# A change to a kernel

A Trainium2 kernel in Tile. Each change is traced through the code before it is run; then its result is given, and at the end why.

## The inputs

From the reference program:

~~~python
D_MODEL = 1024
BATCH = 1
SEQ = 512
DEPTH = 2
HEAD_DIM = 64
N_SB_HEADS = 4
N_MOBA_HEADS = 4
N_MLA_HEADS = 4
N_NSA_HEADS = 4
N_MEM_HEADS = 4
MEM_LEN = 256
BRANCH_W = 4 * HEAD_DIM
N_BRANCHES = 5
Q_BLOCK = 128
MOBA_BLOCK = 256
MOBA_TOPK = 3
MLA_Q_RANK = 256
MLA_KV_RANK = 128
MLA_NOPE = 64
MLA_ROPE = 32
MLA_V = 64
ROPE_THETA = 10000.0
NSA_CMP_LEN = 32
NSA_CMP_STRIDE = 16
NSA_SEL_LEN = 64
NSA_TOPN = 16
NSA_WINDOW = 512
NSA_PHI_HIDDEN = 128
N_GROUPS = 4
EXPERTS_PER_GROUP = 4
N_EXPERTS = N_GROUPS * EXPERTS_PER_GROUP
D_EXPERT = 256
TOPK_IN_GROUP = 2
DEEPNORM_ALPHA = (2.0 * DEPTH) ** 0.25
DEEPNORM_BETA = (8.0 * DEPTH) ** -0.25
LN_EPS = 1e-5
RMS_EPS = 1e-6
NEG = -1e30
BIG = 1e30
IN_TOTAL = sum(IN_SIZES)
IN_SPLITS = tuple(int(c) for c in np.cumsum(IN_SIZES)[:-1])
kernel_name = 'hybrid_gated_sparse_mixers_hmoe'
~~~

The reference program's inputs, by name, type and shape:

~~~text
x: float32 [1, 512, 1024]
mem: float32 [1, 256, 1024]
w_in: float32 [2, 1024, 2860]
g_cq: float32 [2, 256]
g_ckv: float32 [2, 128]
w_uq: float32 [2, 256, 384]
w_ukv: float32 [2, 128, 512]
nsa_pe: float32 [2, 32, 64]
w_phi_k1: float32 [2, 2048, 128]
w_phi_k2: float32 [2, 128, 64]
w_phi_v1: float32 [2, 2048, 128]
w_phi_v2: float32 [2, 128, 64]
w_mem_kv: float32 [2, 1024, 512]
w_br: float32 [2, 5, 256, 1024]
w_gate: float32 [2, 5, 1024, 1024]
b_gate: float32 [2, 5, 1024]
w_out: float32 [2, 1024, 1024]
ln1_g: float32 [2, 1024]
ln1_b: float32 [2, 1024]
w_rg: float32 [2, 1024, 4]
b_rg: float32 [2, 4]
w_re: float32 [2, 4, 1024, 4]
b_re: float32 [2, 4, 4]
w_up: float32 [2, 16, 1024, 512]
w_down: float32 [2, 16, 256, 1024]
ln2_g: float32 [2, 1024]
ln2_b: float32 [2, 1024]
~~~

## The kernel

This version passes the check below. Parts that the changes do not touch are left out, as marked.

~~~python
import math
from contextlib import ExitStack
import numpy as np
import concourse.bass as bass
import concourse.tile as tile
from concourse import mybir
F32 = mybir.dt.float32
F32R = mybir.dt.float32r
BF16 = mybir.dt.bfloat16
I32 = mybir.dt.int32
U32 = mybir.dt.uint32
AF = mybir.ActivationFunctionType
ALU = mybir.AluOpType
AX = mybir.AxisListType
P = 128
D = 1024
S = 512
NT = 4
KT = 8
DEPTH = 2
MEM = 256
ALPHA = (2.0 * DEPTH) ** 0.25
LN_EPS = 1e-5
RMS_EPS = 1e-6
NCMP = 31
BIGN = 1e33
CAP = 112
NE = 16
DE = 256
SLOPES = [2.0 ** (-2.0 * (h + 1)) for h in range(4)]
def host_constants():
    p = np.arange(P, dtype=np.float64)[:, None]
    u = np.arange(S, dtype=np.float64)[None, :]
    dist = p + 384.0 - u
    c = {}
    c["strip"] = np.where(dist >= 0, dist, BIGN).astype(np.float32)
    cs = np.full((P, NT, 32), BIGN, np.float32)
    n = np.arange(NCMP, dtype=np.float64)[None, :]
    for i in range(NT):
        d = 128 * i + p - (16 * n + 31)
        cs[:, i, :NCMP] = np.where(d >= 0, d, BIGN)
    c["cstrip"] = cs
    half = 16
    freqs = np.power(np.float32(10000.0), -np.arange(half, dtype=np.float32) / np.float32(half)).astype(np.float32)
    ang = np.arange(S, dtype=np.float32)[None, :] * freqs[:, None]
    cos, sin = np.cos(ang).astype(np.float32), np.sin(ang).astype(np.float32)
    r = np.concatenate([cos, cos, -sin, sin], 0)
    c["rope"] = np.concatenate([r, r], 0)
    m = np.zeros((P, 2, P), np.float32)
    m[:, 0] = np.eye(P)
    m[:, 1] = np.triu(np.ones((P, P)), 1)
    q = np.arange(P)
    c["mask"] = np.where(np.arange(P + 1)[None, :] <= q[:, None], 0.0, -1e30).astype(np.float32)
    c["mats"] = m
    v = np.zeros((P, 48), np.float32)
    v[:, 0] = q >= 31
    v[:, 32:48] = np.arange(16, 0, -1) / 64.0
    v[:, 8:24] = float(CAP) * np.arange(16)
    v[:, 24:28] = SLOPES
    c["vec"] = v
    c["iota"] = np.tile(np.arange(CAP, dtype=np.float32), (P, 1))
    return c
class Trunk:
    def __init__(self, tc, A, C, out, dbg=None, upto=None):
        self.tc, self.nc, self.A, self.C, self.out = tc, tc.nc, A, C, out
        self.dbg, self.upto = dbg or {}, upto
        self.uid = 0
    def nm(self, s):
        self.uid += 1
        return f"{s}_{self.uid}"
    def dump(self, name, ap):
        if name in self.dbg:
            self.nc.sync.dma_start(self.dbg[name], ap)
    def sb(self, pool, shape, tag, dt=F32):
        return pool.tile(shape, dt, tag=tag, name=self.nm(tag))
    def ps(self, tag, shape=(P, 512)):
        return self.pp[tag].tile(list(shape), F32, tag=tag, name=self.nm(tag))
    def hi(self, out, in_, scale=None, eng="act"):
        nc = self.nc
        if eng == "act":
            if scale is None:
                nc.scalar.copy(out, in_)
            elif isinstance(scale, float):
                nc.scalar.activation(out, in_, AF.Copy, scale=scale)
            else:
                nc.scalar.activation(out, in_, AF.Copy, scale=scale)
        else:
            if scale is None:
                nc.vector.tensor_copy(out, in_)
            else:
                nc.vector.tensor_scalar(out, in_, scale, None, ALU.mult)
    def lo(self, out, in_, hi, scale=None, eng="dve"):
        nc = self.nc
        e = nc.vector if eng == "dve" else nc.gpsimd
        if scale is None:
            e.tensor_tensor(out, in_, hi.bitcast(F32), ALU.subtract)
        else:
            e.scalar_tensor_tensor(out, in_, scale, hi.bitcast(F32), ALU.mult, ALU.subtract)
    def mm(self, out, lhsT, rhs, start, stop):
        self.nc.tensor.matmul(out, lhsT, rhs, start=start, stop=stop)
    def mm3(self, out, ah, al, bh, bl, start, stop):
        self.mm(out, ah, bh, start, False)
        self.mm(out, ah, bl, False, False)
        self.mm(out, al, bh, False, stop)
    def tr(self, out, in_, k=P):
        self.nc.tensor.transpose(out, in_, self.ident[:k, :k])
    def load_w(self, src, shape, tag="rw", pool=None):
        t = self.sb(pool or self.wp, [P, 1024 if tag == "rw" else 256], tag)
        n = 1
        for x in shape:
            n *= x
        v = t[:, :n]
        if len(shape) == 2:
            v = v.rearrange("p (a b) -> p a b", a=shape[0])
        if src is not None:
            self.nc.sync.dma_start(v, src)
        return v
    def split_w(self, raw, tag="wh", eng="dve", pool=None):
        a, b = raw.shape[1:]
        n = a * b if tag == "bh" else 1024
        t = self.sb(pool or self.wp, [P, 2, n], tag, F32R)
        h, l = (t[:, i, : a * b].rearrange("p (a b) -> p a b", a=a) for i in range(2))
        self.hi(h, raw)
        self.lo(l, raw, h, eng=eng)
        return h, l
    def cols(self, w, c0, n):
        return w[:, c0 : c0 + n].rearrange("(k p) c -> p k c", p=P)
    def fm_tile(self, wh, wl, M=P, N=S, x=None, cut=1):
        o = self.ps("f")
        xh, xl = (self.xh, self.xl) if x is None else x
        for c in range(cut):
            n = slice(c * N // cut, (c + 1) * N // cut)
            for k in range(KT):
                for m, (a, b) in enumerate(((wh, xh), (wh, xl), (wl, xh))):
                    self.nc.tensor.matmul(o[:M, n], a[:, k, :M], b[:, k, n], start=c + k + m == 0, stop=k == KT - 1 and m == 2,
                                          skip_group_check=cut > 1)
        return o
    def fm_chunk(self, w, c0, use, n=2, cut=1):
        for j in range(n):
            h, l = self.split_w(self.load_w(self.cols(w, c0 + j * P, P), (KT, P)))
            use(j, self.fm_tile(h, l, cut=cut))
            yield
    def tm_chunk(self, w, c0, use, x=None, nt=NT, outer="k"):
# ... lines 144 to 146 left out
        def part(g, kk, t):
            if g not in hl:
                hl[g] = self.split_w(self.load_w(w[512 * g : 512 * g + 512, c0 : c0 + 256].rearrange("(k p) c -> p k c", p=P), (4, 256)))
            h, l = hl[g]
            k = 4 * g + kk
            sl = slice(t * P, (t + 1) * P)
            d = o[t // 2][:, 256 * (t % 2) : 256 * (t % 2) + 256]
            for m, (a, b) in enumerate(((xh, h), (xh, l), (xl, h))):
                self.nc.tensor.matmul(d, a[:, k, sl], b[:, kk, :], start=k == 0 and m == 0 and t % 2 == 0,
                                      stop=k == KT - 1 and m == 2, skip_group_check=True)
        its = [(g, kk) for g in range(2) for kk in range(4)]
        if outer == "k":
# ... lines 159 to 161 left out
        for t in range(nt):
# ... lines 163 to 166 left out
            yield
    H2 = (slice(0, 64), slice(64, 128))
    def q_stack(self, ps, rows, scale):
        q = self.sb(self.ap, [P, S], "qk", F32R)
        other = self.H2[rows.start == 0]
        self.hi(q[rows, :], ps[rows, :S], scale)
        self.lo(q[other, :], ps[rows, :S], q[rows, :], scale)
        return q
    def k_pair(self, ps, n=S):
        kh = [self.sb(self.ap, [P, S], "qk", F32R) for _ in range(2)]
        kl = self.sb(self.ap, [P, S], "qk", F32R)
        for r, k in zip(self.H2, kh):
            other = self.H2[r.start == 0]
            self.hi(k[r, :n], ps[r, :n])
            self.hi(k[other, :n], ps[r, :n])
            self.lo(kl[r, :n], ps[r, :n], k[r, :n])
        return [(kh[0], kl, self.H2[0]), (kh[1], kl, self.H2[1])]
    def v_split(self, ps, nh=4):
        v = self.sb(self.ap, [P, nh, P], "v", F32R)
        src = ps[:, : nh * 64].rearrange("p (h d) -> p h d", d=64)
        self.hi(v[:, :, 0:64], src)
        self.lo(v[:, :, 64:128], src, v[:, :, 0:64])
        return v
    def score_block(self, i, L, passes, strip, slope=1.0, gate=None, causal=False):
        nc = self.nc
        s = self.ps("s")
        sl = slice(i * P, (i + 1) * P)
        n = len(passes)
        for j, (qq, kk) in enumerate(passes):
            self.mm(s[:, :L], qq(sl), kk(slice(0, L)), j == 0, j == n - 1)
        if causal:
            nc.vector.tensor_tensor(s[:, sl], s[:, sl], self.mask[:, :P], ALU.subtract)
        e = self.sb(self.ap, [P, 516], "ne")
        st = self.sb(self.ap, [P, 4], "st")
# ... lines 201 to 214 left out
    def to_pt(self, e, nb, dst):
        t = self.ps("pt")
        for b in range(nb):
            self.tr(t[:, b * P : (b + 1) * P], e[:, b * P : (b + 1) * P])
        src = t[:, : nb * P].rearrange("p (b q) -> p b q", q=P)
        h, l = dst
        self.hi(h, src)
        self.lo(l, src, h)
    def pv_out(self, pv, o32, at):
        tmp = self.sb(self.ap, [P, S], "ot")
        self.nc.scalar.copy(tmp[0:64, :], pv[64:128, :S])
        self.nc.vector.tensor_tensor(o32[at, :], pv[0:64, :S], tmp[0:64, :], ALU.add)
    def o_split(self, o32):
        o = self.sb(self.gp, [P, 2, S], "oh", F32R)
        h, l = o[:, 0, :], o[:, 1, :]
        self.hi(h, o32)
        self.lo(l, o32, h)
        return h, l
    def o_tile(self):
        return self.sb(self.gp, [P, S], "oo")
    def pt_tiles(self):
        h = self.sb(self.ap, [P, 13 * P], "pth", F32R)
        l = self.sb(self.ap, [P, 13 * P], "ptl", F32R)
        return h, l
    def causal_dst(self, pt, i, rev=False):
        out = []
        for t in pt:
            v = t.rearrange("p (c q) -> p c q", q=P)
            a = v[:, i : i + 3 * i + 1 : 3, :]
            out.append(a)
        return out
    def causal_pv(self, pv, pt, vt, start, stop):
        for j in range(NT):
            n = S - P * j
            c0 = (j + 3 * j) * P
            for m, t in enumerate(pt):
                self.mm(pv[:, P * j : S], vt(j), t[:, c0 : c0 + n], start and j == 0 and m == 0, stop and j == NT - 1 and m == 1)
    def causal_head(self, passes, vt, strip=0, slope=1.0):
        pt = self.pt_tiles()
        for i in range(NT):
            L = P * (i + 1)
            e = self.score_block(i, L, passes, self.strip[:, 384 - P * i : 512] if strip == 0 else None, slope, causal=strip == 1)
            self.to_pt(e, i + 1, self.causal_dst(pt, i))
        pv = self.ps("pv")
        self.causal_pv(pv, pt, vt, True, True)
        return pv
    def std_passes(self, q, k, qr=None):
        kh, kl, r = k
        return [(lambda sl: q[:, sl], lambda sl: kh[:, sl]), (lambda sl: q[r, sl], lambda sl: kl[r, sl])]
    def mem_kv(self, l):
        A = self.A
        self.mk, self.mv = [], []
        mt = [self.sb(self.ap, [P, 2, MEM], "qk", F32R) for _ in range(KT)]
        for t in range(2):
            raw = self.load_w(A["mem"][0, t * P : (t + 1) * P, :], (D,))
            for g in range(2):
                x = self.ps(("pt", "s")[t])
                for j in range(4):
                    k = 4 * g + j
                    self.tr(x[:, j * P : (j + 1) * P], raw[:, k * P : (k + 1) * P])
                for j in range(4):
                    h = mt[4 * g + j][:, 0, t * P : (t + 1) * P]
# ... lines 277 to 281 left out
        for _ in self.tm_chunk(w, 256, lambda t, ps: self.mv.append(self.v_split(ps)), x, 2):
# ... lines 283 to 289 left out
        def __init__(self, tiles):
            self.tiles = tiles
        def __getitem__(self, at):
            return self.tiles[at[1]][:, at[2]]
    def mem_q(self, l, cut=1):
        self.mq = []
        def use(j, ps):
            for r in self.H2:
                self.mq.append(self.q_stack(ps, r, -0.125))
        yield from self.fm_chunk(self.A["w_in"][l], 2604, use, cut=cut)
# ... lines 300 to 317 left out
    def sb_v(self, l, outer="k"):
        self.sv = []
        yield from self.tm_chunk(self.A["w_in"][l], 512, lambda t, ps: self.sv.append(self.v_split(ps)), outer=outer)
# ... lines 321 to 323 left out
        def useq(j, ps):
            for r in self.H2:
                self.sq.append(self.q_stack(ps, r, 0.125))
        def usek(j, ps):
            self.sk += self.k_pair(ps)
        for _ in self.fm_chunk(w, 0, useq):
            pass
        yield
        for _ in self.fm_chunk(w, 256, usek):
            pass
        yield
    def sb_att(self, l, out):
        nc = self.nc
        for pr in range(2):
            o32 = self.o_tile()
            out.append(o32)
            for hh in range(2):
# ... lines 341 to 343 left out
                for i in range(NT):
                    L = P * (i + 1)
# ... lines 346 to 366 left out
        def useq(j, ps):
            for r in self.H2:
                self.bq.append(self.q_stack(ps, r, -0.125 / SLOPES[len(self.bq)]))
        def usek(j, ps):
            self.bk += self.k_pair(ps)
        for _ in self.fm_chunk(w, 768, useq):
            pass
        yield
        for _ in self.fm_chunk(w, 1024, usek):
            pass
        yield
        for _ in self.tm_chunk(w, 1280, lambda t, ps: self.bv.append(self.v_split(ps))):
            pass
        yield
    def moba_att(self, l, out):
        for pr in range(2):
            o32 = self.o_tile()
            out.append(o32)
            for hh in range(2):
                h = 2 * pr + hh
                q, k = self.bq[h], self.bk[h]
                pv = self.causal_head(self.std_passes(q, k), lambda j: self.bv[j][:, h, :], 0, SLOPES[h])
                self.pv_out(pv, o32, self.H2[hh])
                yield
            self.dump(f"o_moba{pr}_{l}", o32)
    def mla_qkv(self, l):
        nc, A = self.nc, self.A
        w = A["w_in"][l]
        SC = -(96.0 ** -0.5)
# ... lines 396 to 418 left out
        u = self.sb(self.wp, [P, 2, 1024], "wh", F32R)
# ... lines 420 to 436 left out
        gp = self.ps("s")
# ... lines 438 to 445 left out
        def normed(c, js):
            rb = self.ps("s")
            for t in range(NT):
                self.tr(rb[:, t * P : (t + 1) * P], rk[:, c + 2 * t : c + 2 * t + 1].to_broadcast([P, P]))
            for j in js:
                x, g = cq[j], self.pcol[:, 40 + j : 41 + j]
                nc.vector.tensor_tensor(x, x, rb, ALU.mult)
                cc[j] = self.sb(self.ap, [P, 2, S], "cp", F32R)
                self.hi(cc[j][:, 0, :], x, g)
                self.lo(cc[j][:, 1, :], x, cc[j][:, 0, :], g)
# ... lines 456 to 511 left out
    def mla_att(self, l, out):
        for pr in range(2):
            o32 = self.o_tile()
            out.append(o32)
            for hh in range(2):
                h = 2 * pr + hh
                (qa, qb), (ka, kb) = self.lq[h], self.lk[h]
                K = slice(0, 96)
# ... lines 520 to 537 left out
        def tile_of(c0, c1):
            raw = self.load_w(None, (KT, P))
            nc.sync.dma_start(raw[:, :, 0:64], self.cols(w, 2208 + c0, 64))
            nc.sync.dma_start(raw[:, :, 64:128], self.cols(w, 2208 + c1, 64))
            return self.fm_tile(*self.split_w(raw))
# ... lines 543 to 614 left out
        def useq(j, ps):
            for r in self.H2:
                self.nq.append(self.q_stack(ps, r, -0.125 / SLOPES[len(self.nq)]))
        for _ in self.fm_chunk(w, 1952, useq):
# ... lines 619 to 697 left out
    def setup(self):
        nc, C = self.nc, self.C
        cp = self.cp
        def ld(name, shape, src=None, tag=None):
            t = cp.tile(shape, F32, tag=tag or name, name=tag or name)
            nc.sync.dma_start(t, C[name] if src is None else src)
            return t
        self.ident = ld("mats", [P, P], C["mats"][:, 0, :], "ident")
        self.zeros = cp.tile([P, 1], F32, tag="zeros", name="zeros")
        nc.vector.memset(self.zeros, 0.0)
        self.ones = cp.tile([P, 2], F32, tag="ones", name="ones")
        nc.vector.memset(self.ones, 1.0)
        self.mhalf = cp.tile([P, 16], F32, tag="mhalf", name="mhalf")
        nc.vector.memset(self.mhalf, -0.5)
        self.onesb = cp.tile([P, P], BF16, tag="onesb", name="onesb")
        nc.vector.memset(self.onesb, 1.0)
        self.trib = cp.tile([P, P], BF16, tag="trib", name="trib")
        self.gate = cp.tile([P, NT, 12], F32, tag="gate", name="gate")
        self.ld = ld
    def setup_rest(self):
        C, ld = self.C, self.ld
        self.mask = ld("mask", [P, P + 1])
        self.strip = ld("strip", [P, S])
        self.vec = ld("vec", [P, 48])
        self.prio = self.vec[:, 32:48]
        self.cstrip = ld("cstrip", [P, NT, 32])
        self.rope = ld("rope", [P, S])
        tri = self.sb(self.base, [P, P], "mg")
        self.nc.sync.dma_start(tri, C["mats"][:, 1, :])
        self.nc.vector.tensor_copy(self.trib, tri)
# ... lines 728 to 735 left out
        ps = self.ps("f")
# ... lines 737 to 741 left out
    def x_tile(self, src, t, tag="f"):
        for g in range(2):
            x = self.ps(tag)
            for j in range(4):
                self.tr(x[:, j * P : (j + 1) * P], src[:, (4 * g + j) * P : (4 * g + j + 1) * P])
            v = x.rearrange("p (k q) -> p k q", q=P)
            h = self.xh[:, 4 * g : 4 * g + 4, t * P : (t + 1) * P]
            self.hi(h, v)
            self.lo(self.xl[:, 4 * g : 4 * g + 4, t * P : (t + 1) * P], v, h)
    @staticmethod
    def weave(*parts):
        at = sorted(((j + 0.5 + 0.01 * i) / n, i) for i, (g, n) in enumerate(parts) for j in range(n))
        for _, i in at:
            next(parts[i][0], None)
        for g, _ in parts:
            for _ in g:
                pass
    def start(self, l):
        A = self.A
# ... lines 761 to 800 left out
    def new_x(self):
        self.xh = self.sb(self.base, [P, KT, S], "xh", F32R)
        self.xl = self.sb(self.base, [P, KT, S], "xl", F32R)
    def fill_rows(self, n, after):
        with self.tc.issue_after(after.ins):
            self.nc.gpsimd.dma_start(self.xd[n * CAP : (n + 1) * CAP, :].rearrange("p (a c) -> p a c", c=S),
                                     self.rope[:CAP].unsqueeze(1).to_broadcast([CAP, 2, S]))
    def norm(self, st, eps=LN_EPS):
        nc = self.nc
        mv = self.sb(self.rp, [P, 4], "mv")
        nc.vector.bn_aggr(mv[:, 0:2], st)
        nc.vector.tensor_scalar(mv[:, 1:2], mv[:, 1:2], eps, None, ALU.add)
        nc.gpsimd.tensor_tensor(mv[:, 2:3], mv[:, 1:2], self.mhalf[:, 0:1], ALU.pow)
        nc.vector.tensor_scalar(mv[:, 0:1], mv[:, 0:1], -1.0, None, ALU.mult)
        nc.vector.tensor_tensor(mv[:, 3:4], mv[:, 0:1], mv[:, 2:3], ALU.mult)
        return mv[:, 0:1], mv[:, 2:3], mv[:, 3:4]
    def affine(self, out, x, gb):
        self.nc.vector.tensor_tensor(out, x, gb[0], ALU.mult)
        self.nc.gpsimd.tensor_tensor(out, out, gb[1], ALU.add)
    def ln_params(self, which, l, pool, tag):
        t = self.sb(pool, [P, 2, D], tag)
        for j, n in enumerate(("g", "b")):
            self.nc.scalar.dma_start(t[:, j, :], self.A[f"ln{which}_{n}"][l].unsqueeze(0).to_broadcast([P, D]))
        return t[:, 0, :], t[:, 1, :]
    def w_out(self, l, h_dram):
# ... lines 826 to 829 left out
        pieces = [(p, k) for p in range(2) for k in range(KT)]
        wt = {}
        def weights(n):
            while len(wt) < min(n, len(pieces)):
                p, k = pieces[len(wt)]
                tag, pool = self.hl_slot()
                h, lw = self.split_w(self.load_w(w[k * P : (k + 1) * P, :], (1, D)), tag, "pool" if (p, k) in self.wo_pool else "dve", pool)
                wt[p, k] = h[:, 0, :], lw[:, 0, :]
# ... lines 838 to 845 left out
        with tc.tile_pool(name=f"hr{l}", bufs=1, reuse_waits="tile") as hrp:
            hrp = self.bufs(hrp)
            hrs, todo = {}, []
            def rows(t):
                hrs[t] = self.sb(hrp, [P, D], "hr")
                nc.scalar.dma_start(hrs[t], h_dram[t * P : (t + 1) * P, :])
            def tick(n=1):
                for x in list(todo):
                    x[0] -= n
                    while x[0] <= 0:
                        d = next(x[1], None)
                        if d is None:
                            todo.remove(x)
                            break
                        x[0] = d
            for p in range(2):
                ts = (2 * p, 2 * p + 1)
                o = {(t, half): self.ps("pv" if t % 2 and half else "f") for t in ts for half in range(2)}
                def mul(t, half, k):
                    c = slice(512 * half, 512 * half + 512)
                    sl = slice(t * P, (t + 1) * P)
                    self.mm3(o[t, half], mh[:, k, sl], ml[:, k, sl], wt[p, k][0][:, c], wt[p, k][1][:, c], k == 0, k == KT - 1)
                    tick()
# ... lines 869 to 880 left out
                for t in ts:
# ... lines 882 to 893 left out
                    if p == 0:
                        rows(t + 2)
            while todo:
                tick()
    def rows_done(self, t, o, hr, gb, pool):
# ... lines 899 to 902 left out
        for half in range(2):
            c = slice(512 * half, 512 * half + 512)
            nc.vector.scalar_tensor_tensor(hr[:, c], hr[:, c], ALPHA, o[half], ALU.mult, ALU.add)
            nc.vector.bn_stats(st[:, half, :], hr[:, c])
# ... lines 907 to 909 left out
        for half in range(2):
            self.logits(lp, xT[half], half)
        nmu, r, shift = self.norm(st)
        lg = self.lg[:, t, :]
        nc.vector.scalar_tensor_tensor(lg, self.rb[:, 1, :], nmu, lp[:, :20], ALU.mult, ALU.add)
        nc.vector.scalar_tensor_tensor(lg, lg, r, self.rb[:, 0, :], ALU.mult, ALU.add)
        nc.scalar.activation(hr, hr, AF.Identity, bias=shift, scale=r)
        for n in ((slice(0, D),) if t < NT - 1 else (slice(512, D), slice(0, 512))):
            e = nc.vector if n.stop == 512 else nc.gpsimd
            e.tensor_tensor(hr[:, n], hr[:, n], gb[0][:, n], ALU.mult)
# ... lines 920 to 922 left out
        if t == NT - 1:
            self.xT = self.sb(self.base, [P, 2, 2, KT, CAP], "xh", F32R)
            self.yb = self.sb(self.base, [P, 4, D], "xl")
            self.iota = self.yb[:, 1, 0:CAP]
            nc.scalar.dma_start(self.iota, self.C["iota"])
            self.xp, self.one = {}, self.yb[:, 0, : 2 * NT * CAP].rearrange("p (e t s) -> p e t s", e=2, t=NT)
            self.own_rows(0, range(NT - 1))
        self.places(t, mb)
# ... lines 931 to 933 left out
    def router_w(self, l, pool):
# ... lines 935 to 937 left out
        for g in range(4):
            nc.scalar.dma_start(raw[:, :, 4 + 4 * g : 8 + 4 * g], A["w_re"][l, g].rearrange("(k p) e -> p k e", p=P))
        rb = self.sb(pool, [P, 20], "h1T")
        nc.scalar.dma_start(rb[:, 0:4], A["b_rg"][l].unsqueeze(0).to_broadcast([P, 4]))
        nc.scalar.dma_start(rb[:, 4:20], A["b_re"][l].rearrange("g e -> (g e)").unsqueeze(0).to_broadcast([P, 16]))
        self.wr = self.sb(pool, [P, KT, 20], "wr")
        nc.vector.tensor_tensor(self.wr, raw, self.pcol[:, 43:51].unsqueeze(2).to_broadcast([P, KT, 20]), ALU.mult)
        o = self.ps("s")
        for k in range(KT):
            self.mm(o[:, :20], self.pcol[:, 51 + k : 52 + k].to_broadcast([P, P]), raw[:, k, :], k == 0, k == KT - 1)
        for k in range(KT):
            self.mm(o[:, 32:52], self.ones[:, 0:1].to_broadcast([P, P]), self.wr[:, k, :], k == 0, k == KT - 1)
        self.rb = self.sb(pool, [P, 2, 20], "rb")
        nc.vector.tensor_tensor(self.rb[:, 0, :], o[:, :20], rb, ALU.add)
        nc.vector.tensor_copy(self.rb[:, 1, :], o[:, 32:52])
    def logits_in(self, x, half, pool):
        xT = self.sb(pool, [P, 4, P], "h1T")
        ps = self.ps("s")
        for j in range(4):
            k = 4 * half + j
            self.tr(ps[:, j * P : (j + 1) * P], x[:, k * P : (k + 1) * P])
        self.nc.scalar.copy(xT, ps.rearrange("p (k q) -> p k q", q=P))
        return xT
    def logits(self, o, xT, half):
        for j in range(4):
            k = 4 * half + j
            self.mm(o[:, :20], xT[:, j, :], self.wr[:, k, :], k == 0, k == KT - 1)
    def route_start(self):
        rp = self.rp
        self.lg = self.sb(rp, [P, NT, 20], "lg")
        self.gm = self.sb(rp, [P, NT], "gm")
        self.ev = self.sb(rp, [P, NT, 2], "ev")
        self.M = self.sb(rp, [P, NT, 2, 16], "M")
        self.own = self.sb(rp, [P, NT, 16], "own")
        self.sidx = self.sb(rp, [P, NT, 2], "sidx", I32)
        self.cb = self.sb(rp, [P, NT + 1, 16], "cb", BF16)
        self.nc.vector.memset(self.cb[:, 0, :], 0.0)
        self.scat = []
    def first_max(self, v, mx):
        V = self.nc.vector
        k = self.sb(self.rp, [P, 5], "gk")
        V.tensor_reduce(mx, v, AX.X, ALU.max)
        V.scalar_tensor_tensor(k[:, 0:4], v, mx, self.prio[:, 12:], ALU.is_equal, ALU.mult)
        V.tensor_reduce(k[:, 4:5], k[:, 0:4], AX.X, ALU.max)
        return k
    def route(self, t, lg):
        rp, V = self.rp, self.nc.vector
# ... lines 985 to 988 left out
        V.tensor_tensor(el.rearrange("p (g e) -> p g e", g=4), lg[:, 4:20].rearrange("p (g e) -> p g e", g=4),
                        goh.unsqueeze(2).to_broadcast([P, 4, 4]), ALU.add)
        M, v, z = self.M[:, t], self.sb(rp, [P, 2, 8], "v8"), self.sb(rp, [P, 2, 16], "z")
        V.max(v[:, 0], el)
# ... lines 993 to 995 left out
        for c in range(2):
            V.tensor_scalar(M[:, c], z[:, 1], v[:, 1, c : c + 1], None, ALU.is_equal)
        V.tensor_copy(self.ev[:, t], v[:, 0, 0:2])
        mb = self.sb(rp, [P, 16], "mb", BF16)
# ... lines 1000 to 1002 left out
    def places(self, t, mb):
        nc, rp = self.nc, self.rp
        V = nc.vector
        M = self.M[:, t]
        rk = self.ps("pt")
        self.mm(rk[:, :16], self.onesb, self.cb[:, t, :], True, False)
        self.mm(rk[:, :16], self.trib, mb, False, True)
        slot, tmp = self.sb(rp, [P, 16], "slot"), self.sb(rp, [P, 2, 16], "rtmp")
        rank = tmp[:, 0]
        V.tensor_scalar(slot, rk[:, :16], float(self.cap), 65536.0, ALU.is_ge, ALU.mult)
        V.tensor_tensor(rank, rk[:, :16], self.vec[:, 8:24], ALU.add)
        V.tensor_tensor(slot, slot, rank, ALU.add)
        V.scalar_tensor_tensor(self.own[:, t], mb, -65536.0, slot, ALU.mult, ALU.add)
        si = self.sb(rp, [P, 2], "si")
        V.tensor_tensor(tmp, M, slot.unsqueeze(1).to_broadcast([P, 2, 16]), ALU.mult)
        V.tensor_reduce(si, tmp, AX.X, ALU.add)
        self.routed = V.tensor_copy(self.sidx[:, t, :], si)
        for c in range(2):
            i = nc.gpsimd.indirect_dma_start(
                out=self.xd[:, :], out_offset=bass.IndirectOffsetOnAxis(ap=self.sidx[:, t, c : c + 1], axis=0),
                in_=self.h1[:, t, :], in_offset=None, bounds_check=NE * CAP - 1, oob_is_err=False)
            for o in self.scat:
                self.tc.declare_no_dep(i.ins, o.ins, reason="rows of other tokens")
            self.scat.append(i)
    def route_rest(self):
        nc, rp = self.nc, self.rp
        V = nc.vector
        tot = self.ps("pt")
        self.mm(tot[:, :16], self.onesb, self.cb[:, NT, :], True, True)
        cnt = self.sb(rp, [P, 2], "cnt")
        V.tensor_reduce(cnt[:, 0:1], tot[:, :16], AX.X, ALU.max)
# ... lines 1034 to 1037 left out
        w = self.sb(rp, [P, 8, NT, 2], "rw")
        V.tensor_tensor(tmp, self.M, self.own.unsqueeze(2).to_broadcast([P, NT, 2, 16]), ALU.mult)
        V.tensor_reduce(w[:, 0], tmp, AX.X, ALU.add)
        V.tensor_tensor(tm2, self.M.rearrange("p t c e -> p (t c) e"), self.vec[:, 8:24].unsqueeze(1).to_broadcast([P, NT * 2, 16]), ALU.mult)
        V.tensor_reduce(w[:, 1], tm2, AX.X, ALU.add)
        V.tensor_scalar(w[:, 3], w[:, 0], 0.0, None, ALU.is_ge)
# ... lines 1044 to 1046 left out
        self.gidx = self.sb(rp, [P, NT, 2], "gidx", I32)
        V.tensor_scalar(w[:, 2], w[:, 2], float((NE - 1) * CAP - 1), None, ALU.min)
        V.tensor_copy(self.gidx, w[:, 2])
        eg = self.sb(rp, [P, NT, 4], "eg")
        V.tensor_tensor(eg, self.lg[:, :, 0:4], self.gm.unsqueeze(2).to_broadcast([P, NT, 4]), ALU.subtract)
        nc.scalar.activation(eg, eg, AF.Exp)
        V.tensor_reduce(w[:, 4, :, 0], eg, AX.X, ALU.add)
        e = w[:, 5]
        V.tensor_tensor(e, self.ev, self.ev[:, :, 0:1].to_broadcast([P, NT, 2]), ALU.subtract)
        nc.scalar.activation(e, e, AF.Exp)
        V.tensor_reduce(w[:, 4, :, 1], e, AX.X, ALU.add)
        V.tensor_tensor(w[:, 6, :, 0], w[:, 4, :, 0], w[:, 4, :, 1], ALU.mult)
        V.reciprocal(w[:, 6, :, 0], w[:, 6, :, 0])
        V.tensor_tensor(e, e, w[:, 6, :, 0:1].to_broadcast([P, NT, 2]), ALU.mult)
        wo = w[:, 7]
        self.wc = self.sb(rp, [P, NT, 2], "wc")
        V.tensor_scalar(e, e, 1.0 / ALPHA, None, ALU.mult)
        V.tensor_tensor(wo, e, w[:, 3], ALU.mult)
        V.tensor_tensor(self.wc, e, wo, ALU.subtract)
        V.tensor_tensor(w[:, 1], self.wc, self.M[:, :, :, NE - 1], ALU.mult)
        V.tensor_tensor(self.wc, self.wc, w[:, 1], ALU.subtract)
        self.we = self.sb(rp, [P, NT], "we")
        V.tensor_reduce(self.we, w[:, 1], AX.X, ALU.add)
        V.tensor_tensor(tmp, self.M, wo.unsqueeze(3).to_broadcast([P, NT, 2, 16]), ALU.mult)
        self.ow = self.sb(rp, [P, NT, 16], "ow")
        V.tensor_tensor(self.ow, tmp[:, :, 0], tmp[:, :, 1], ALU.add)
    def swiglu(self, ps, pool, tag, n=P):
        nc = self.nc
        t = self.sb(pool, [P, DE], tag)[:n]
        nc.scalar.activation(t, ps[:n, :DE], AF.Tanh, scale=0.5)
        nc.vector.scalar_tensor_tensor(t, t, 1.0, ps[:n, :DE], ALU.add, ALU.mult)
        nc.vector.tensor_tensor(t, t, ps[:n, DE : 2 * DE], ALU.mult)
        return t
    def past_capacity(self, l):
        nc, A = self.nc, self.A
        for t in range(NT):
            h1T = self.yb[:, 3, :].rearrange("p (k q) -> p k q", k=KT)
            w1 = self.yb[:, 1, :]
            for g in range(2):
                ps = self.ps("f")
                for j in range(4):
                    self.tr(ps[:, j * P : (j + 1) * P], self.h1[:, t, (4 * g + j) * P : (4 * g + j + 1) * P])
                nc.scalar.copy(h1T[:, 4 * g : 4 * g + 4, :], ps.rearrange("p (k q) -> p k q", q=P))
            for e in range(NE):
                up = self.ps("f")
                for j in range(4):
                    w = w1.rearrange("p (k f) -> p k f", k=2)
                    nc.sync.dma_start(w, A["w_up"][l, e, 256 * j : 256 * j + 256, :].rearrange("(k p) f -> p k f", p=P))
                    for k in range(2):
                        self.mm(up, h1T[:, 2 * j + k, :], w[:, k, :], j + k == 0, j + k == 4)
                hh = self.swiglu(up, self.gp, "gt")
                tp = self.ps("pv")
                for j in range(2):
                    self.tr(tp[:, j * P : (j + 1) * P], hh[:, j * P : (j + 1) * P])
                hT = self.sb(self.gp, [P, DE], "oo")
                nc.vector.tensor_scalar(hT, tp[:, :DE], 0.5, None, ALU.mult)
                y = [self.ps("pt"), self.ps("pt")]
                for j in range(2):
                    nc.sync.dma_start(w1, A["w_down"][l, e, P * j : P * j + P, :])
                    for half in range(2):
                        self.mm(y[half], hT[:, j * P : (j + 1) * P], w1[:, 512 * half : 512 * half + 512], j == 0, j == 1)
                for half in range(2):
                    c = slice(512 * half, 512 * half + 512)
                    nc.vector.scalar_tensor_tensor(self.h1[:, t, c], y[half], self.ow[:, t, e : e + 1], self.h1[:, t, c], ALU.mult, ALU.add)
    def load_pieces(self, l, n):
        nc, A = self.nc, self.A
        while len(self.pieces) < min(n, 6 * NE):
            e, j = divmod(len(self.pieces), 6)
            pool, tag = self.slots[self.slot % len(self.slots)]
            self.slot += 1
            while tag == "re" and len(self.pieces) >= self.re_end:
                pool, tag = self.slots[self.slot % len(self.slots)]
                self.slot += 1
            t = self.sb(pool, [P, 1024], tag)
            if j < 4:
                v = t.rearrange("p (k f) -> p k f", k=2)
                nc.sync.dma_start(v, A["w_up"][l, e, 256 * j : 256 * j + 256, :].rearrange("(k p) f -> p k f", p=P))
            else:
                v = t.rearrange("p (k f) -> p k f", k=1)
                nc.sync.dma_start(v, A["w_down"][l, e, P * (j - 4) : P * (j - 3), :].rearrange("(k p) f -> p k f", p=P))
            self.pieces.append(v)
    def hl_slot(self):
        self.nhi += 1
        return ("wh", self.wp) if (self.nhi - 1) % (self.nwh + self.neh) < self.nwh else ("eh", self.pre)
    def expert_split(self, n):
        if n not in self.hl:
            tag, pool = self.hl_slot()
            self.hl[n] = self.split_w(self.pieces[n], tag, "pool" if (n % 6 in self.pool_lo if n >= self.npre else n in self.pre_pool) else "dve", pool)
        return self.hl.pop(n) if n not in range(self.npre) else self.hl[n]
    def own_rows(self, e, ts):
        if 0 in ts:
            self.xp[e] = [self.ps(("s", "f")[e]) for _ in range(2)]
        for t in ts:
            one = self.one[:, e, t]
            self.nc.vector.tensor_scalar(one, self.iota, self.own[:, t, e : e + 1], 65536.0 - CAP * e, ALU.subtract, ALU.is_equal)
            for g in range(2):
                for j in range(4):
                    k = 4 * g + j
                    self.nc.tensor.matmul(self.xp[e][g][:, j * CAP : (j + 1) * CAP], self.h1[:, t, k * P : (k + 1) * P], one,
                                          start=t == 0 and j == 0, stop=t == NT - 1, skip_group_check=True)
    def rows_in(self, e, q):
        return q.dma_start(self.yb[:CAP, 2 + e % 2, :], self.xd[e * CAP : (e + 1) * CAP, :])
    def expert_x(self, e):
        xh, xl = self.xT[:, e % 2, 0], self.xT[:, e % 2, 1]
        for g in range(2):
            if e in self.xp:
                x = self.xp[e][g]
            else:
                x = self.ps("s")
                for j in range(4):
                    k = 4 * g + j
                    self.tr(x[:, j * CAP : (j + 1) * CAP], self.yb[:CAP, 2 + e % 2, k * P : (k + 1) * P], CAP)
            v = x[:, : 4 * CAP].rearrange("p (k q) -> p k q", q=CAP)
            self.hi(xh[:, 4 * g : 4 * g + 4, :], v)
            self.lo(xl[:, 4 * g : 4 * g + 4, :], v, xh[:, 4 * g : 4 * g + 4, :])
    def expert_up(self, l, e, j):
        if j == 0:
            self.up[e] = self.ps("f")
        xh, xl = self.xT[:, e % 2, 0], self.xT[:, e % 2, 1]
        self.load_pieces(l, 6 * e + j + 1)
        h, lw = self.expert_split(6 * e + j)
        up = self.up[e][:CAP]
        for kk in range(2):
            k = 2 * j + kk
            self.mm(up, xh[:, k, :], h[:, kk, :], k == 0, False)
            self.mm(up, xh[:, k, :], lw[:, kk, :], False, False)
            self.mm(up, xl[:, k, :], h[:, kk, :], False, k == KT - 1)
    def expert_down(self, l, e, j, hT, y):
        self.load_pieces(l, 6 * e + 5 + j)
        h, lw = self.expert_split(6 * e + 4 + j)
        js = slice(j * CAP, (j + 1) * CAP)
        for half in range(2):
            c = slice(512 * half, 512 * half + 512)
            self.mm(y[half], hT[:, 0, js], h[:, 0, c], j == 0, False)
            self.mm(y[half], hT[:, 0, js], lw[:, 0, c], False, False)
            self.mm(y[half], hT[:, 1, js], h[:, 0, c], False, j == 1)
    def experts(self, l):
        nc = self.nc
        self.up = {}
        self.rows_in(3, nc.sync)
        for j in range(4):
            self.expert_up(l, 0, j)
            if j == 1:
                self.own_rows(1, range(NT))
                self.expert_x(1)
        for e in range(NE - 1):
            self.expert_step(l, e)
    def expert_step(self, l, e):
        nc = self.nc
        more = e + 1 < NE
        hh = self.swiglu(self.up[e], *((self.ep, "sw") if more else (self.gp, "gt")), CAP)
        if more:
            self.expert_up(l, e + 1, 0)
        tp = self.ps("pv")
        for j in range(2):
            self.tr(tp[:, j * CAP : (j + 1) * CAP], hh[:, j * P : (j + 1) * P], CAP)
        hT = self.sb(self.ep, [P, 2, 2 * CAP], "hT", F32R) if more else self.sb(self.gp, [P, 2, 2 * CAP], "bh", F32R)
        self.hi(hT[:, 0, :], tp[:, : 2 * CAP], 0.5)
        self.lo(hT[:, 1, :], tp[:, : 2 * CAP], hT[:, 0, :], 0.5)
        if more:
            self.expert_up(l, e + 1, 1)
        if e + 2 < NE:
            self.expert_x(e + 2)
            if e + 4 < NE:
                self.rows_in(e + 4, self.xq)
        y = [self.ps("pt")[:CAP], self.ps("pt")[:CAP]]
        for j in range(2):
            self.expert_down(l, e, j, hT, y)
        yo = self.yb[:, e % 2, :] if more else self.sb(self.gp, [P, D], "oh")
        for half in range(2):
            c = slice(512 * half, 512 * half + 512)
            if more or half == 0:
                nc.scalar.copy(yo[:CAP, c], y[half])
            else:
                nc.vector.tensor_copy(yo[:CAP, c], y[half])
        if more:
            self.yq.dma_start(self.yd[e * CAP : (e + 1) * CAP, :], yo[:CAP])
            for j in (2, 3):
                self.expert_up(l, e + 1, j)
        else:
            self.y = yo
    def last_expert(self, l):
        nc = self.nc
        e = NE - 1
        one = self.sb(self.pre, [P, D], "rp")
        iota, one = one[:, NT * CAP : (NT + 1) * CAP], one[:, : NT * CAP]
        nc.sync.dma_start(iota, self.C["iota"])
        for t in range(NT):
            o = one[:, t * CAP : (t + 1) * CAP]
            nc.vector.tensor_scalar(o, iota, self.own[:, t, e : e + 1], 65536.0 - CAP * e, ALU.subtract, ALU.is_equal)
            nc.vector.tensor_scalar(o, o, self.we[:, t : t + 1], None, ALU.mult)
        ys = []
        for t in range(NT):
            ys.append([self.sb(self.pre, [P, D], "rp") for _ in range(2)])
            for c in range(2):
                nc.gpsimd.indirect_dma_start(
                    out=ys[t][c], out_offset=None, in_=self.yd[:, :],
                    in_offset=bass.IndirectOffsetOnAxis(ap=self.gidx[:, t, c : c + 1], axis=0),
                    bounds_check=e * CAP - 1, oob_is_err=False)
        self.expert_step(l, e)
        n = nc.values_load(self.cnt[0:1, 0:1], min_val=0, max_val=S)
        with self.tc.If(n > self.cap):
            self.past_capacity(l)
        ps = self.ps("s")
        for t in range(NT):
            self.tr(ps[:CAP, t * P : (t + 1) * P], one[:, t * CAP : (t + 1) * CAP])
        self.oneT = self.sb(self.gp, [P, S], "oo")
        nc.scalar.copy(self.oneT[:CAP], ps[:CAP])
        for t in range(NT):
            for half in range(2):
                c = slice(512 * half, 512 * half + 512)
                x, y = self.h1[:, t, c], [y[:, c] for y in ys[t]]
                if t in self.cmb_pool:
                    nc.scalar.activation(y[0], y[0], AF.Copy, scale=self.wc[:, t, 0:1])
                    nc.gpsimd.tensor_tensor(x, x, y[0], ALU.add)
                else:
                    nc.vector.scalar_tensor_tensor(x, y[0], self.wc[:, t, 0:1], x, ALU.mult, ALU.add)
                nc.vector.scalar_tensor_tensor(x, y[1], self.wc[:, t, 1:2], x, ALU.mult, ALU.add)
    def combine(self, l):
        nc = self.nc
        gb = []
        for n in ("g", "b"):
            for half, tag in enumerate(("mt", "mt") if n == "g" else ("mt", "krh")):
                t = self.sb(self.ap, [P, 512], tag)
                nc.scalar.dma_start(t, self.A[f"ln2_{n}"][l, 512 * half : 512 * half + 512].unsqueeze(0).to_broadcast([P, 512]))
                gb.append(t)
        last = l == DEPTH - 1
        if not last:
            self.new_x()
            self.layer_cols(l + 1)
        def parts(t):
            h = self.h1[:, t, :]
            st = self.sb(self.rp, [P, 2, 6], "bst")
            halves = [h[:, 512 * i : 512 * i + 512] for i in range(2)]
            for i, x in enumerate(halves):
                o = self.ps("pt")
                self.mm(o, self.oneT[:CAP, t * P : (t + 1) * P], self.y[:CAP, 512 * i : 512 * i + 512], True, True)
                nc.vector.tensor_tensor(x, x, o, ALU.add)
                nc.vector.bn_stats(st[:, i, :], x)
            _, r, shift = self.norm(st, LN_EPS / ALPHA ** 2)
            for i, x in enumerate(halves):
                nc.scalar.activation(x, x, AF.Identity, bias=shift, scale=r)
                for j in range(2):
                    (nc.gpsimd if (i, j) in self.cmb_gb else nc.vector).tensor_tensor(x, x, gb[2 * j + i], (ALU.mult, ALU.add)[j])
                if last:
                    nc.sync.dma_start(self.out[0, t * P : (t + 1) * P, 512 * i : 512 * i + 512], x)
            yield
            if not last:
                nc.sync.dma_start(self.hd[t * P : (t + 1) * P, :], h)
                if "h2" in self.dbg:
                    nc.sync.dma_start(self.dbg["h2"][t * P : (t + 1) * P, :], h)
                self.x_tile(h, t, "s")
            yield
        return [parts(t) for t in range(NT)]
    def open_gat(self, n):
        st = ExitStack()
        self.gp = self.bufs(st.enter_context(self.tc.tile_pool(name=f"gat{n}", bufs=1, reuse_waits="tile", side="right")))
        return st
    def layer(self, l, gat):
        nc, tc = self.nc, self.tc
        with tc.tile_pool(name=f"att{l}", bufs=1, reuse_waits="tile") as ap:
            self.ap = self.bufs(ap)
            self.start(l)
            last = self.mixer(l)
        for _ in self.gates(l, *last, False):
            pass
        gat.close()
        with tc.tile_pool(name=f"pre{l}", bufs=1, reuse_waits="tile") as pre:
            pre = self.bufs(pre)
            self.nhi, self.slot, self.pieces = 0, 0, []
            nrp, nre = self.BUFS["rp"], self.BUFS["re"]
            self.pre = pre
            self.slots = [(pre, "rp")] * nrp + [(self.wp, "rw")] * self.nrw
            self.w_out(l, self.A["x"][0] if l == 0 else self.hd)
            with tc.tile_pool(name=f"exp{l}", bufs=1, reuse_waits="tile") as ep:
                self.ep = self.bufs(ep)
                self.slots += [(self.ep, "re")] * nre
                self.load_pieces(l, nrp + self.nrw + self.nfirst)
                i = self.rows_in(2, nc.sync)
                with tc.issue_after(i.ins):
                    self.load_pieces(l, len(self.slots))
                self.hl = {}
                with tc.issue_after(self.routed.ins):
                    self.route_rest()
                    for j in range(self.npre):
                        self.expert_split(j)
                self.experts(l)
            gat = self.open_gat(l + 1)
            self.last_expert(l)
        return gat
    BUFS = dict(rb=2, bh=2, gt=2, oo=4, oh=2, qk=14, v=6, ne=3, st=6, ot=2, mt=3, cp=2, uw=3,
                wo=5, hr=3, h1T=2, mv=2, s1=2, bst=2, sw=2, hT=2, rp=18, re=4, eh=2, rtmp=2, rbig=2, y=8)
    nrw, nwh = 3, 3
    nfirst, npre = 0, 5
    pre_pool = ()
    re_end = 94
    gap, order = (3, 2, 8), "m01mm021v3v2v3v"
    cmb_pool, cmb_gb = (2, 3), ((1, 1),)
    wo_pool = ((1, 1), (1, 3), (1, 5))
    neh = BUFS["eh"]
    pool_lo = (2,)
    qs = "pp"
    class _Pool:
        def __init__(self, pool, bufs):
            self.pool, self.bufs = pool, bufs
        def tile(self, shape, dt, tag, name):
            return self.pool.tile(shape, dt, tag=tag, name=name, bufs=self.bufs.get(tag, 1))
    def bufs(self, pool):
        return self._Pool(pool, self.BUFS)
    def run(self):
        tc, nc = self.tc, self.nc
        self.cap = getattr(self, "cap", CAP)
        with ExitStack() as ctx:
            self.cp = ctx.enter_context(tc.tile_pool(name="const", bufs=1))
            self.wp = self._Pool(ctx.enter_context(tc.tile_pool(name="wts", bufs=1)), dict(rw=self.nrw, wh=self.nwh))
            self.rp = self.bufs(ctx.enter_context(tc.tile_pool(name="route", bufs=1)))
            self.base = self._Pool(ctx.enter_context(tc.tile_pool(name="base", bufs=1)), {})
            dp = ctx.enter_context(tc.tile_pool(name="rows", bufs=1, space=bass.MemoryType.DRAM))
            self.xd = dp.tile([NE * CAP, D], F32, tag="xd", name="xd")
            self.yd = dp.tile([(NE - 1) * CAP, D], F32, tag="yd", name="yd")
            self.hd = dp.tile([S, D], F32, tag="hd", name="hd")
            self.pp = {}
            for tag, n in (("f", 3), ("s", 2), ("pt", 2), ("pv", 1)):
                self.pp[tag] = ctx.enter_context(tc.tile_pool(name=f"ps_{tag}", bufs=n, space=bass.MemoryType.PSUM))
            self.xq = {'s': nc.sync, 'a': nc.scalar, 'p': nc.gpsimd}[self.qs[0]]
            self.yq = {'s': nc.sync, 'a': nc.scalar, 'p': nc.gpsimd}[self.qs[1]]
            self.setup()
            gat = self.open_gat(0)
# ... lines 1375 to 1378 left out
            with tc.tile_pool(name="tail", bufs=1, reuse_waits="tile") as ap:
# ... lines 1380 to 1383 left out
_INS = ["x", "mem", "w_in", "g_cq", "g_ckv", "w_uq", "w_ukv", "nsa_pe", "w_phi_k1", "w_phi_k2", "w_phi_v1", "w_phi_v2",
        "w_mem_kv", "w_br", "w_gate", "b_gate", "w_out", "ln1_g", "ln1_b", "w_rg", "b_rg", "w_re", "b_re", "w_up", "w_down",
        "ln2_g", "ln2_b"]
def kernel(**inputs):
# ... lines 1388 to 1393 left out
    arrays, A, C = {}, {}, {}
    for name in _INS:
        a = _np.ascontiguousarray(inputs[name])
        arrays[f"in_{name}_dram"] = a
        A[name] = nc.dram_tensor(f"in_{name}_dram", a.shape, _mybir.dt.from_np(a.dtype), kind="ExternalInput").ap()
    for name, a in host_constants().items():
        arrays[f"const_{name}_dram"] = a
        C[name] = nc.dram_tensor(f"const_{name}_dram", a.shape, _mybir.dt.from_np(a.dtype), kind="ExternalInput").ap()
    out = nc.dram_tensor("out_0_dram", (1, S, D), _mybir.dt.float32, kind="ExternalOutput").ap()
# ... lines 1403 to 1407 left out
~~~

## The check

Each version is built for the chip and then run in the instruction-level simulator with its race detector on. The run must end, and the outputs must be finite and agree with the reference within bounds. A version can fail by a data race, a semaphore race, a deadlock, NaN or inf, wrong values, a read of memory that it has not written, or a refusal by the build. The simulator fills memory that was never written with NaN and refuses most reads of bytes that still belong to an earlier tile. Tile gives a tile its slot at its first write; tiles of one tag take their slots in the order in which the code first writes them, while other ready work may be reordered; a deadlock over slots is found when the kernel is built.

## Change 1, to the kernel above

~~~diff
--- before.py
+++ after.py
@@ -57,6 +57,7 @@
     v[:, 32:48] = np.arange(16, 0, -1) / 64.0
     v[:, 8:24] = float(CAP) * np.arange(16)
     v[:, 24:28] = SLOPES
+    v[:, 28] = q
     c["vec"] = v
     c["iota"] = np.tile(np.arange(CAP, dtype=np.float32), (P, 1))
     return c
@@ -1098,7 +1099,7 @@
                 tp = self.ps("pv")
                 for j in range(2):
                     self.tr(tp[:, j * P : (j + 1) * P], hh[:, j * P : (j + 1) * P])
-                hT = self.sb(self.gp, [P, DE], "oo")
+                hT = self.sb(self.gp, [P, DE], "rb")
                 nc.vector.tensor_scalar(hT, tp[:, :DE], 0.5, None, ALU.mult)
                 y = [self.ps("pt"), self.ps("pt")]
                 for j in range(2):
@@ -1114,9 +1115,6 @@
             e, j = divmod(len(self.pieces), 6)
             pool, tag = self.slots[self.slot % len(self.slots)]
             self.slot += 1
-            while tag == "re" and len(self.pieces) >= self.re_end:
-                pool, tag = self.slots[self.slot % len(self.slots)]
-                self.slot += 1
             t = self.sb(pool, [P, 1024], tag)
             if j < 4:
                 v = t.rearrange("p (k f) -> p k f", k=2)
@@ -1190,6 +1188,9 @@
                 self.own_rows(1, range(NT))
                 self.expert_x(1)
         for e in range(NE - 1):
+            if e == self.ys_at:
+                self.ys = [[self.sb(self.pre, [P, D], "rp") for _ in range(2)] for _ in range(NT)]
+                self.slot += 2 * NT
             self.expert_step(l, e)
     def expert_step(self, l, e):
         nc = self.nc
@@ -1212,46 +1213,37 @@
         y = [self.ps("pt")[:CAP], self.ps("pt")[:CAP]]
         for j in range(2):
             self.expert_down(l, e, j, hT, y)
-        yo = self.yb[:, e % 2, :] if more else self.sb(self.gp, [P, D], "oh")
-        for half in range(2):
-            c = slice(512 * half, 512 * half + 512)
-            if more or half == 0:
-                nc.scalar.copy(yo[:CAP, c], y[half])
-            else:
-                nc.vector.tensor_copy(yo[:CAP, c], y[half])
         if more:
-            self.yq.dma_start(self.yd[e * CAP : (e + 1) * CAP, :], yo[:CAP])
+            yo = self.yb[:CAP, e % 2, :]
+            for half in range(2):
+                nc.scalar.copy(yo[:, 512 * half : 512 * half + 512], y[half])
+            self.yq.dma_start(self.yd[e * CAP : (e + 1) * CAP, :], yo)
             for j in (2, 3):
                 self.expert_up(l, e + 1, j)
         else:
-            self.y = yo
+            self.y = [self.sb(self.gp, [P, D], "oh", F32R)[:CAP] for _ in range(2)]
+            for half in range(2):
+                c = slice(512 * half, 512 * half + 512)
+                self.hi(self.y[0][:, c], y[half])
+                self.lo(self.y[1][:, c], y[half], self.y[0][:, c])
     def last_expert(self, l):
         nc = self.nc
-        e = NE - 1
-        one = self.sb(self.pre, [P, D], "rp")
-        iota, one = one[:, NT * CAP : (NT + 1) * CAP], one[:, : NT * CAP]
-        nc.sync.dma_start(iota, self.C["iota"])
+        e, ys = NE - 1, self.ys
         for t in range(NT):
-            o = one[:, t * CAP : (t + 1) * CAP]
-            nc.vector.tensor_scalar(o, iota, self.own[:, t, e : e + 1], 65536.0 - CAP * e, ALU.subtract, ALU.is_equal)
-            nc.vector.tensor_scalar(o, o, self.we[:, t : t + 1], None, ALU.mult)
-        ys = []
-        for t in range(NT):
-            ys.append([self.sb(self.pre, [P, D], "rp") for _ in range(2)])
             for c in range(2):
                 nc.gpsimd.indirect_dma_start(
                     out=ys[t][c], out_offset=None, in_=self.yd[:, :],
                     in_offset=bass.IndirectOffsetOnAxis(ap=self.gidx[:, t, c : c + 1], axis=0),
                     bounds_check=e * CAP - 1, oob_is_err=False)
+        ps = self.ps("s")
+        for t in range(NT):
+            self.mm(ps[:CAP, t * P : (t + 1) * P], self.own[:, t, e : e + 1].to_broadcast([P, CAP]), self.ident, True, True)
+        self.oneT = self.sb(self.gp, [P, S], "oo", F32R)[:CAP]
+        nc.vector.tensor_scalar(self.oneT, ps[:CAP], self.vec[:CAP, 28:29], CAP * e - 65536.0, ALU.subtract, ALU.is_equal)
         self.expert_step(l, e)
         n = nc.values_load(self.cnt[0:1, 0:1], min_val=0, max_val=S)
         with self.tc.If(n > self.cap):
             self.past_capacity(l)
-        ps = self.ps("s")
-        for t in range(NT):
-            self.tr(ps[:CAP, t * P : (t + 1) * P], one[:, t * CAP : (t + 1) * CAP])
-        self.oneT = self.sb(self.gp, [P, S], "oo")
-        nc.scalar.copy(self.oneT[:CAP], ps[:CAP])
         for t in range(NT):
             for half in range(2):
                 c = slice(512 * half, 512 * half + 512)
@@ -1280,8 +1272,9 @@
             halves = [h[:, 512 * i : 512 * i + 512] for i in range(2)]
             for i, x in enumerate(halves):
                 o = self.ps("pt")
-                self.mm(o, self.oneT[:CAP, t * P : (t + 1) * P], self.y[:CAP, 512 * i : 512 * i + 512], True, True)
-                nc.vector.tensor_tensor(x, x, o, ALU.add)
+                for j in range(2):
+                    self.mm(o, self.oneT[:, t * P : (t + 1) * P], self.y[j][:, 512 * i : 512 * i + 512], j == 0, j == 1)
+                nc.vector.scalar_tensor_tensor(x, o, self.we[:, t : t + 1], x, ALU.mult, ALU.add)
                 nc.vector.bn_stats(st[:, i, :], x)
             _, r, shift = self.norm(st, LN_EPS / ALPHA ** 2)
             for i, x in enumerate(halves):
@@ -1339,7 +1332,7 @@
     nrw, nwh = 3, 3
     nfirst, npre = 0, 5
     pre_pool = ()
-    re_end = 94
+    ys_at = 13
     gap, order = (3, 2, 8), "m01mm021v3v2v3v"
     cmb_pool, cmb_gb = (2, 3), ((1, 1),)
     wo_pool = ((1, 1), (1, 3), (1, 5))
~~~

### Trace

1. The hunks, in order.
   - a) `v[:, 28] = q` fills one column of the constant `vec`.
   - b) `hT` in `past_capacity` moves from tag "oo" to tag "rb" of `self.gp`.
   - c) The `re_end` skip in `load_pieces` goes.
   - d) At `e == self.ys_at` (13), eight "rp" tiles are named and `self.slot += 8`.
   - e) The last expert's output becomes two F32R "oh" tiles, high and low.
   - f) The `one`/`iota` tile goes. `oneT` is now built from four fp32 matmuls into one "s" bank, then a DVE compare into an F32R "oo" tile, before `expert_step(15)`.
   - g) `combine` does two F32R matmuls and multiplies by `self.we`.
   - h) `re_end` is replaced by `ys_at`.

2. Hunk a. `q = np.arange(P)` has shape (128,), so partition s holds s. The other fills are columns 0, 8:24, 24:28 and 32:48, so 28 was free among the printed fills. `ld("vec", [P, 48])` copies all 48 columns in `setup_rest`, long before the last expert. The array is fp32, so 0..127 are exact.

3. Hunks c and d: can a weight piece land in a "re" slot after `ep` closes? `slots` has 18 rp, 3 rw and 4 re entries, 25 in all. The first calls load 21 and then 25 pieces, and each piece advances `slot` by one. Before `expert_step(13)`, step 12 ended with `expert_up(l, 13, 3)`, which loads up to 6*13+4 = 82, so `slot` is 82 and becomes 90.
   - Pieces 82, 83, 84: slots 90..92, %25 = 15..17, rp.
   - Pieces 85..87: 18..20, rw.
   - Pieces 88..91: 21..24, re.
   - Pieces 92..95: slots 100..103, %25 = 0..3, rp.

   Expert 15's up pieces are 90..93, consumed in `expert_step(14)` inside `ep`. Pieces 94 and 95 are loaded by `expert_down(15)` after `ep` closes and are in rp, whose pool `pre` is still open. In the old code they fell at 94%25 = 19 and 20, rw, so the removed skip never acted. Part of `w_out` is left out. A call to `load_pieces` there would leave `slot` equal to the piece count while it asked for 21 or fewer.

4. Can the eight early-named tiles deadlock the rp tag? A slot is taken at first write. The write order is pieces 75..81, then 82..84, then 92 and 93, then eight gathers in `last_expert`, then 94 and 95. The 18 slots then turn over as follows: 82..84 replace 57..59, 92..93 replace 60..61, the gathers replace 62..67 and 75..76, and 94..95 replace 77..78. Piece 78 belongs to expert 13 and is read in step 12. None of these releases depends on a gather or on pieces 94 and 95. The eight `ys` stay live to the end, leaving ten slots for two pieces. No cycle arises.

5. Are the gathers still well formed? `ys[t][c]` is [P, 1024] fp32 as before, `gidx` and bounds are unchanged, and `yd` is complete only after step 14's store. The gathers stand after that store in the code, and Tile orders them through the DRAM tile. `self.ys` is assigned for both layers, since `range(15)` reaches 13.

6. Hunk f, arithmetic. Output `ps[s, q] = sum_p own[p,t,15] * ident[p,q] = own[q,t,15]` for s in 0..111. For a chosen token under capacity, `own = rank + 1680 - 65536`. The compare `(own - s) == 1680 - 65536` gives s = rank. The old form was `iota - own == 65536 - 1680`, the same equation. An unchosen token has `own >= 1680`, and a chosen one past capacity has rank + 1680, since 65536 cancels. Neither can match. Every value is an integer below 2^18, and the zero products are finite, so the fp32 result is exact.

7. Hunk f, the bank. Four matmuls with start True write columns 128t..128t+127 of one 2 KiB bank. `first_mm` clears bits and not data, as the Trainium skill's PSUM page states, and no group continues after another opens. All 512 columns of 112 partitions are written before the DVE reads `ps[:CAP]`. Both operands are fp32, and a step-0 lhsT already appears in `router_w`, on `pcol`. The pointer scalar `vec[:CAP, 28:29]` starts at partition 0 with 112 rows, and the other scalar is an immediate.

8. Is F32R legal here? `oneT` is written as F32R by DVE and holds only 0 and 1. `y[0]` is written by ACT copy and `y[1]` by DVE subtract with one PSUM input. Both matmul operands in `combine` are F32R with K = 112, M = 128, N = 512, one bank. High plus low restores the value, and the accumulation runs j == 0 start to j == 1 stop with both into the same `o`.

9. Hunk g, weight. Previously `we` was multiplied into the one-hot per token before the transpose. Now `scalar_tensor_tensor(x, o, self.we[:, t:t+1], x, mult, add)` applies it per output partition, which is the token. The result is equal. `we` is written in `route_rest` for this layer. The next write of it is the following layer's `route_rest`, after the combine that feeds that layer's input. Only `o` is in PSUM.

10. Tags in `gp`. "oh" has 2 buffers, and both now stay live until `combine` ends. Does a later "oh" write have to come before those reads? The printed user is `o_split` in the next layer, whose attention outputs need x from `x_tile` of combined rows. `start` and `mixer` are partly left out, so their exact order is unseen. "oo" holds `oneT` across the `If`. The 64 `hT` tiles inside the `If` no longer rotate through that tag, and use "rb" with 2 buffers, each read by the matmuls before its reuse. Its size is 1 KiB per buffer. Whether another `gp` tile carries that tag is not printed, and the growth is at most 2 KiB, with no total to form.

11. PSUM pools in the last step: "s" gives one of 2 banks, read by one DVE op and then free. `expert_step(15)` uses "pv" and "pt". The `y` banks are read by ACT and DVE one after another, since `lo` reads the high part that ACT wrote. For half 1, ACT reads the other bank. `pieces` 94 and 95 are DMA-written before their split.

12. Weighing. No step found a fault. The riskiest new access is the placement of pieces 94 and 95, loaded after `ep` has closed, which `self.slot += 2 * NT` puts at entries 2 and 3, in rp. Next comes the pair of live "oh" tiles. The one-hot equation closes exactly through `CAP * e - 65536.0`. The residual risk is SBUF space for "rb" and the unseen weave. The forecast is a pass.

Verdict before the run: it passes the check (chance of passing: 82 in 100).

### Result

The version passed the check.

## Why change 1 passed

A near version deadlocked:

~~~text
DeadlockException: Deadlock detected!
Tile oo_1509_7790 (needed by I-7757, BassTileConditionalBlock from kernel.py::1245) is waiting for a slot of tag 'oo' of pool 'gat1' (bufs=4); only 1 of that tag's slots is held (by oo_1492_7701), but this control-flow block can't start until as many are free as its body uses.
Tile bh_2136_11167 (needed by I-11168, InstTensorCopy from kernel.py::83) is waiting for a slot of tag 'bh' of pool 'gat1' (bufs=2); all of that tag's slots are held by bh_2091_10924, bh_2129_11122.
[cut]
~~~

From that version to this one:

~~~diff
--- before.py
+++ after.py
@@ -1100,5 +1100,5 @@
                 for j in range(2):
                     self.tr(tp[:, j * P : (j + 1) * P], hh[:, j * P : (j + 1) * P])
-                hT = self.sb(self.gp, [P, DE], "oo")
+                hT = self.sb(self.gp, [P, DE], "rb")
                 nc.vector.tensor_scalar(hT, tp[:, :DE], 0.5, None, ALU.mult)
                 y = [self.ps("pt"), self.ps("pt")]
~~~

The place that could most easily have broken is the tag of `hT` inside `past_capacity`, the body of `with self.tc.If(n > self.cap)`. This change writes `self.oneT` in tag "oo" of `self.gp` before that `If`, and `combine` reads it after the `If`. One "oo" slot is therefore held across the block.

The near version still had `hT = self.sb(self.gp, [P, DE], "oo")`. Its message says that tag 'oo' of 'gat1' has 4 buffers, that 1 is held by `oo_1492_7701`, and that the block "can't start until as many are free as its body uses". The body names 4 × 16 = 64 `hT` tiles, so it likely asks for all 4 slots. The held tile is likely `oneT`, whose readers come after the block, so neither side can move. The 'bh' line is likely a consequence; the message does not link the two.

`hT = self.sb(self.gp, [P, DE], "rb")` keeps this version right: the body then takes nothing from "oo", and no printed line holds a "rb" slot of that pool across the `If`. In the passing kernel `hT` was in "oo" too, but `oneT` was first written after the `If`.

The deciding rule comes from the message. The deadlock is found while building, so no program exists for a chip.

The trace in hindsight. The forecast was right. Step 10 came nearest: it saw that "oo" holds `oneT` across the `If` and that the 64 `hT` tiles leave that tag, but it never asked how many free slots the block needs before it starts, and step 12 ranked pieces 94 and 95 as the riskiest access instead. The recount agrees: pieces 94 and 95 take entries 2 and 3, and the gathers replace 62..67, 75 and 76. Step 10 left the space for "rb" and the order around `start` and `mixer` open, and step 3 left `w_out` open. The pass settles that the build found room and no deadlock there. Behaviour on a chip was not run.

To carry over. When a change makes a tile live across a `tc.If`, compare its pool and tag with those of the tiles inside the body: for a tag whose tiles in the body are all first written there, as with `hT`, the block starts only once as many of its slots are free as the body uses.
